# A change to a kernel

A Trainium2 kernel in Tile. Each change is traced through the code before it is run; then its result is given, and at the end why.

## The inputs

From the reference program:

~~~python
D_MODEL = 1024
BATCH = 1
SEQ = 512
DEPTH = 1
PLE_DIM = 256
NORM_EPS = 1e-6
DA_HEADS = 4
DA_HEAD_DIM = 64
DA_V_DIM = 2 * DA_HEAD_DIM
DA_QK = DA_HEADS * 2 * DA_HEAD_DIM
DA_WIDTH = DA_HEADS * DA_V_DIM
DA_IN_WIDTH = 2 * DA_QK + DA_WIDTH
ROPE_THETA = 500000.0
ROT_DIM = DA_HEAD_DIM // 4
Q_BLOCK = 128
RW_HEAD = 64
RW_WIDTH = D_MODEL - DA_WIDTH
RW_HEADS = RW_WIDTH // RW_HEAD
DECAY_LORA = 64
AAA_LORA = 64
GATE_LORA = 128
RW_IN_WIDTH = 3 * RW_WIDTH + DECAY_LORA + AAA_LORA + GATE_LORA
RW_GN_EPS = 64e-5
IN_WIDTH = DA_IN_WIDTH + RW_IN_WIDTH
PEER_HEADS = 8
N_KEYS = 128
N_EXPERTS = N_KEYS * N_KEYS
PEER_TOPK = 16
PEER_QDIM = 256
PEER_HALF = PEER_QDIM // 2
TOKEN_BLOCK = 128
kernel_name = "hymba_diffattn_rwkv7_peer_block"
~~~

The reference program's inputs, by name, type and shape:

~~~text
x: float32 [1, 512, 1024]
p: float32 [1, 1, 512, 256]
positions: int32 [1, 512]
norm_mix_g: float32 [1, 1024]
w_in: float32 [1, 1024, 3328]
lam_q1: float32 [1, 64]
lam_k1: float32 [1, 64]
lam_q2: float32 [1, 64]
lam_k2: float32 [1, 64]
da_subln_g: float32 [1, 128]
rw_mu: float32 [1, 1792]
rw_w0: float32 [1, 512]
rw_w_up: float32 [1, 64, 512]
rw_a0: float32 [1, 512]
rw_a_up: float32 [1, 64, 512]
rw_g_up: float32 [1, 128, 512]
rw_k_k: float32 [1, 512]
rw_k_a: float32 [1, 512]
rw_r_k: float32 [1, 8, 64]
rw_ln_g: float32 [1, 512]
rw_ln_b: float32 [1, 512]
w_out: float32 [1, 1024, 1024]
norm_ffn_g: float32 [1, 1024]
peer_w_q: float32 [1, 1024, 2048]
peer_sub_keys: float32 [1, 8, 2, 128, 128]
peer_u: float32 [1, 16384, 1024]
peer_v: float32 [1, 16384, 1024]
norm_ple_g: float32 [1, 1024]
ple_gate_w: float32 [1, 1024, 1024]
ple_proj_w: float32 [1, 256, 1024]
norm_final_g: float32 [1024]
~~~

## The kernel

This version passes the check below. Parts that the changes do not touch are left out, as marked.

~~~python
import math
from contextlib import ExitStack
import numpy as np
import concourse.bass as bass
import concourse.tile as tile
from concourse import mybir
F32 = mybir.dt.float32
F32R = mybir.dt.float32r
F16 = mybir.dt.float16
I32 = mybir.dt.int32
U32 = mybir.dt.uint32
AF = mybir.ActivationFunctionType
OP = mybir.AluOpType
AX = mybir.AxisListType
PSUM = bass.MemoryType.PSUM
T = 512
D = 1024
NB = 4
KC = 8
RW0 = 1536
LORA0 = 3072
NEG = -3.0e38
MASK = -2.0 ** 127
EPS = 1e-6
LAM_INIT = 0.8 - 0.6 * math.exp(-0.3 * 0)
EXPH = math.exp(-0.5)
NKEY = 128
WEAVE = (0, (1, 1, 1, 1, 1, 1, 0, 0), (1, 1, 1, 1, 1, 1, 0, 0), (1, 1, 1, 1, 1, 1, 0, 0), (1, 1, 1, 1, 1, 1, 0, 0))
PACE = (0, 0, 4, 0)
SUMJ = 3
MARK = "r"
DAP = 4
STEPS = 4
DA0 = (1, (0,))
PLE0 = (0, 1, 2, 3, 4, 5, 6, 7)
PLE1 = (1, (0,))
DA1 = (3, (0, 1))
def bcast_row(ap, n):
    return bass.AP(tensor=ap.tensor, offset=ap.offset, ap=[[0, 128], [1, n]])
def by_row(ap):
    return bass.AP(tensor=ap.tensor, offset=ap.offset, ap=[[512, 4], [2048, 32], [1, 512]])
class Kernel:
    def __init__(self, tc, a, dbg=None):
        self.tc, self.nc, self.a = tc, tc.nc, a
        self.dbg = dbg or {}
        self.flip = 0
    def debug(self, name, src, dst=None):
        if name in self.dbg:
            self.nc.sync.dma_start(self.a[name] if dst is None else dst, src)
    def setup(self, base, wp):
        nc = self.nc
        self.wp = wp
        self.ident = base.tile([128, 128], F32, name="ident")
        nc.gpsimd.memset(self.ident, 1.0)
        nc.gpsimd.affine_select(self.ident, self.ident, pattern=[[1, 128]], base=0, channel_multiplier=-1,
                                compare_op=OP.is_equal, fill=0.0)
        self.eps = base.tile([128, 1], F32, name="eps")
        nc.vector.memset(self.eps, EPS)
    def pool(self, ctx, name, bufs=1, **kw):
        if kw.get("space") != bass.MemoryType.DRAM:
            kw["reuse_waits"] = "tile"
        return ctx.enter_context(self.tc.tile_pool(name=name, bufs=bufs, **kw))
    def load_bcast(self, pool, name, n, **kw):
        t = pool.tile([128, n], F32, name="b_" + name, **kw)
        self.nc.sync.dma_start(t, bcast_row(self.a[name], n))
        return t
    def rsqrt(self, pool, x, cols, name):
        nc = self.nc
        half = pool.tile([128, cols], F32, name=name + "h")
        nc.vector.tensor_scalar(half, x, -0.5, None, op0=OP.mult)
        bits = pool.tile([128, cols], I32, name=name + "i")
        nc.vector.tensor_scalar(bits, x.bitcast(I32), 1, None, op0=OP.logical_shift_right)
        guess = pool.tile([128, cols], I32, name=name)
        nc.vector.tensor_scalar(guess, bits, -1.0, float(0x5F3759DF), op0=OP.mult, op1=OP.add)
        y, t = guess.bitcast(F32), bits.bitcast(F32)
        for _ in range(3):
            nc.vector.tensor_tensor(t, y, half, op=OP.mult)
            nc.vector.tensor_tensor(t, t, y, op=OP.mult)
            nc.vector.scalar_tensor_tensor(y, t, 1.5, y, op0=OP.add, op1=OP.mult)
        return y
    def rstd(self, pool, ss, n, eps, cols=1, name="rs"):
        r = pool.tile([128, cols], F32, name=name + "m")
        self.nc.vector.tensor_scalar(r, ss, 1.0 / n, eps, op0=OP.mult, op1=OP.add)
        return self.rsqrt(pool, r, cols, name)
    def behind(self, i, first):
        self.tc.add_manual_dep(i.ins, first.ins.name, mybir.DependencyInfo(
            mybir.DependencyClass.NoSync, mybir.DependencyReason.DATA), reason="order")
    def squares(self, scr, h, ss):
        self.behind(self.nc.scalar.activation(scr, h, AF.Square, accum_out=ss), self.last_hi)
    def rms(self, r, ss):
        nc = self.nc
        nc.scalar.activation(r, ss, AF.Sqrt, bias=self.eps, scale=1.0 / D)
        nc.vector.reciprocal(r, r)
    def split_later(self, hi, lo, src, eng=None, g=None):
        nc = self.nc
        eng = eng or nc.vector
        if g is not None and eng is nc.gpsimd:
            eng.tensor_scalar(src, src, g, None, op0=OP.mult)
            g = None
        self.last_hi = nc.scalar.activation(hi, src, AF.Copy, **({} if g is None else {"scale": g}))
        def rest():
            if g is None:
                n = src.shape[-1]
                step = n // 4 if eng is nc.gpsimd and len(src.shape) == 2 and n == D else n
                for c in range(0, n, step):
                    s = (slice(None),) * (len(src.shape) - 1) + (slice(c, c + step),)
                    self.last_lo = eng.tensor_tensor(lo[s], src[s], hi[s].bitcast(F32), op=OP.subtract)
            else:
                self.last_lo = eng.scalar_tensor_tensor(lo, src, g, hi.bitcast(F32), op0=OP.mult, op1=OP.subtract)
        return rest
    def split(self, *args, **kw):
        self.split_later(*args, **kw)()
    def transpose_split(self, psum, xn, hi, lo, t0=0, k_to=0, tag="tp"):
        nc = self.nc
        nk = xn.shape[1] // 128
# ... lines 116 to 122 left out
    def fetch(self, src, pattern=None):
        raw = self.wp.tile([128, D], F32, name="wraw", tag="raw", bufs=3)
# ... lines 125 to 130 left out
    def halves_of(self, n):
        whi = self.wp.tile([128, D], F32R, name="whi", tag="hi", bufs=2)
        wlo = self.wp.tile([128, D], F32R, name="wlo", tag="lo", bufs=2)
        return whi[:, :n], wlo[:, :n]
    def halves(self, raw, eng=None):
# ... lines 136 to 138 left out
    def stream(self, w, c0, n, nk=KC, eng=None, g=None):
        for k in range(0, nk, 2):
            raw = self.fetch(w[k * 128:(k + 2) * 128, c0:c0 + n].rearrange("(k p) n -> p k n", k=2))
            if g is None:
# ... lines 143 to 145 left out
            for j in range(2):
                s = slice(j * n, (j + 1) * n)
                if g is not None:
                    self.split(hi[:, s], lo[:, s], raw[:, s], eng, g[:, k + j:k + j + 1])
                yield k + j, hi[:, s], lo[:, s]
# ... lines 151 to 153 left out
    def proj_steps(self, psum, hi, lo, w, c0, n, consume, nk=KC, eng=None, g=None, among={}):
        nc = self.nc
        accs = [psum.tile([128, 512], F32, name=f"acc{b}", tag="acc", bufs=4) for b in range(NB)]
        for k, whi, wlo in self.stream(w, c0, n, nk, eng, g):
# ... lines 158 to 165 left out
            if k < nk - 1:
                yield
        for b in range(NB):
            consume(b, accs[b][:, :n])
        yield
    def resident(self, pool, w, ks, eng=None, g=None):
        out = []
        for k in ks:
# ... lines 174 to 179 left out
            self.split(hi, lo, raw, eng[k % len(eng)] if eng else None, None if g is None else g[:, k:k + 1])
            out.append((hi, lo))
        return out
    def proj_block(self, psum, hi, lo, w, consume, bufs=4):
        for e in range(2):
            self.proj_parts(psum, [(hi, lo, e)], w, [lambda ps: consume(e, ps)], bufs)
    def proj_parts(self, psum, parts, w, consumers, bufs=4):
        nc = self.nc
        outs = [psum.tile([128, 512], F32, name="accr", tag="acc", bufs=bufs) for _ in parts]
# ... lines 189 to 197 left out
    def mixer_consts(self, pool):
# ... lines 199 to 220 left out
        full = self.p2("mask", [128, 2, 128])
# ... lines 222 to 341 left out
    def p2(self, name, shape=(128, 512), dt=F32):
        return self.pages.tile(list(shape), dt, name=name, tag="p2", bufs=32)
    def p4(self, name, shape=(128, 1024), dt=F32):
        return self.pages.tile(list(shape), dt, name=name, tag="p4", bufs=12)
    def shift_group(self, rs, alloc, g0, n):
# ... lines 347 to 349 left out
        mu = self.p2("mu")
        nc.sync.dma_start(mu[:, :n], bcast_row(self.a["rw_mu"][:, g0:g0 + n], n))
        def consume(b, ps):
            zt[b] = self.p2("z")
# ... lines 354 to 357 left out
        def shift(b):
            z, zp = zt[b], self.p2("zp")
# ... lines 360 to 371 left out
    def rw_keys(self, k):
        nc, sm, p2 = self.nc, self.small, self.p2
        kk = p2("kk")
        self.behind(nc.vector.tensor_mul(kk, k, self.k_k), self.last_lo)
        sq = p2("ksq")
# ... lines 377 to 384 left out
    def rw_prepare(self, b, psum, r, k, v, kk, lx, st):
        nc = self.nc
        ident, sm, p2, p4 = self.ident, self.small, self.p2, self.p4
# ... lines 388 to 398 left out
        st["lg"] = sm.tile([128, 128], F32, name="lg", bufs=NB)
# ... lines 400 to 402 left out
        sw = p2("sw")
# ... lines 404 to 406 left out
        aa = p2("aa")
# ... lines 408 to 410 left out
        e_in, e_inv, e_ex, e_end = p2("e_in"), p2("e_inv"), p2("e_ex"), p2("e_end")
# ... lines 412 to 421 left out
        st["pc"] = sm.tile([128, 4, 4], F32, name="pcc", bufs=NB)
        nc.scalar.activation(st["pc"], pp, AF.Exp)
        yield
        ka = p2("ka")
# ... lines 426 to 433 left out
        yield
        be, kt = p2("be"), p2("kt")
# ... lines 436 to 440 left out
        st["bonus"] = sm.tile([128, 8], F32, name="bonus", bufs=NB)
        bh, kh = aa, k2
        nc.vector.tensor_mul(bh, aa, e_end)
        self.anchor = nc.vector.tensor_mul(kh, k2, e_end)
        nc.sync.dma_start(by_row(self.d_bh[b]), bh)
        nc.sync.dma_start(by_row(self.d_kh[b]), kh)
        yield
        nc.vector.tensor_reduce(st["bonus"], bon.rearrange("p (h i) -> p h i", h=8), axis=AX.X, op=OP.add)
        art = p4("art", [128, 4, 2, 128])
        bet, ktt = p2("beT"), p2("ktT")
        st["rtT"] = p2("rtT", [128, 4, 128])
        for src, dst in ((be, bet), (al, art[:, :, 0, :]), (rt, art[:, :, 1, :]), (kt, ktt)):
            pt = psum.tile([128, 4, 128], F32, name="ptr", tag="tp")
            for m in range(4):
                nc.tensor.transpose(pt[:, m, :], src[:, m * 128:(m + 1) * 128], ident)
            if dst is bet or dst is ktt:
                nc.scalar.activation(dst, pt.rearrange("p m t -> p (m t)"), AF.Copy)
            else:
                nc.scalar.activation(dst, pt, AF.Copy)
                if src is rt:
                    self.anchor = nc.vector.tensor_copy(st["rtT"], pt)
        yield
        st["ab"] = self.diagonal(psum, bet, art, "ab")
        yield
        for c in range(4):
            ad = self.ad[b // 2]
            dst = bass.AP(tensor=ad.tensor, offset=ad.offset + (b % 2 * 32 + c * 8) * 1024,
                          ap=[[32, 32], [1024, 8], [1, 32]])
            nc.sync.dma_start(dst, st["ab"][32 * c:32 * c + 32, :, 0, :])
        ak = self.diagonal(psum, ktt, art, "ak")
        yield
        for x, dram in ((0, self.d_xg[b][:, 512:1024]), (1, self.d_yk[b])):
            pg = psum.tile([128, 8, 64], F32, name="pg", tag="mm")
            for h in range(8):
                for c in range(4):
                    q = slice(32 * c, 32 * c + 32)
                    nc.tensor.matmul(pg[q, h, :], ak[q, h, x, :], v[q, h * 64:h * 64 + 64], start=True, stop=True)
            g = p2("akv")
            nc.scalar.activation(g, pg.rearrange("p h v -> p (h v)"), AF.Copy)
            nc.sync.dma_start(dram, g)
            yield
    def corners(self):
        return [(i % 2, (i // 2 + 2 * (i % 2)) % 4) for i in range(8)]
    def diagonal(self, psum, lhs, art, name):
        nc = self.nc
        ps = [psum.tile([128, 4, 2, 32], F32, name="psA", tag="mm") for s in range(2)]
        for m in range(4):
            for s, c in self.corners():
                q, d = slice(64 * s, 64 * s + 64), slice(32 * c, 32 * c + 32)
                nc.tensor.matmul(ps[s][d, m, :, :], lhs[q, m * 128 + 32 * c:m * 128 + 32 * c + 32], art[q, m, :, d],
                                 start=True, stop=True)
        a = self.p2(name, [128, 8, 2, 32])
        for s in range(2):
            self.anchor = nc.vector.tensor_tensor(
                a[:, s:8:2, :, :], ps[s], self.mask2[:, None, :, :].to_broadcast([128, 4, 2, 32]), op=OP.mult)
        return a
    def rw_solve(self, half):
        nc = self.nc
        u = self.p4("sol_u", [128, 32, 32])
        x, pr = (self.p2(y, [128, 16, 32]) for y in ("sol_x", "sol_p"))
        uf, xf = (y.rearrange("p s t -> p (s t)") for y in (u, x))
        nc.gpsimd.memset(x, 0.0)
        for par in range(2):
            q = slice(64 * par, 64 * par + 64)
            nc.sync.dma_start(uf[q], self.ad[half])
            nc.gpsimd.memset(xf[q, par:512:34], 1.0)
        nc.gpsimd.memset(uf[:, 0:1024:33], 1.0)
        for t in range(1, 32):
            n, m = (t + 1) // 2, t + 1
            self.behind(nc.vector.tensor_tensor(pr[:, :n, :m], x[:, :n, :m],
                                                u[:, None, :m, t].to_broadcast([128, n, m]), op=OP.mult), self.anchor)
            nc.vector.tensor_reduce(x[:, :n, t], pr[:, :n, :m], axis=AX.X, op=OP.add)
            yield
        td = self.td[half]
        for par in range(2):
            dst = bass.AP(tensor=td.tensor, offset=td.offset + 32 * par, ap=[[1024, 64], [64, 16], [1, 32]])
            nc.sync.dma_start(dst, x[64 * par:64 * par + 64])
    def rw_solved(self, b, st, post, psum):
        nc = self.nc
        tt = self.p4("tt", [128, 8, 128])
        nc.gpsimd.memset(tt, 0.0)
        for c in range(4):
            q = slice(32 * c, 32 * c + 32)
            td = self.td[b // 2]
            src = bass.AP(tensor=td.tensor, offset=td.offset + (b % 2 * 32 + c * 8) * 1024,
                          ap=[[32, 32], [1024, 8], [1, 32]])
            nc.sync.dma_start(tt[q, :, 32 * c:32 * c + 32], src)
        xg = self.p4("xg", [128, 2, 512])
        nc.sync.dma_start(xg.rearrange("p x c -> p (x c)"), self.d_xg[b])
        st["bh"], st["yk"] = self.p2("bhr"), self.p2("ykr")
        nc.sync.dma_start(st["bh"], by_row(self.d_bh[b]))
        nc.sync.dma_start(st["yk"], self.d_yk[b])
        st["bk"], st["uv"] = self.p4("bk", [128, 4, 4, 64]), self.p4("uv", [128, 4, 4, 64])
        for par in range(2):
            o = 64 * par
            for dst, x in ((st["bk"][o:o + 32], self.d_bh[b]), (st["bk"][o + 32:o + 64], self.d_kh[b]),
                           (st["uv"][o + 32:o + 64], self.d_v[b])):
                nc.sync.dma_start(dst.rearrange("p c m i -> p (c m) i"), bass.AP(tensor=x.tensor, offset=x.offset + o,
                                                                                 ap=[[2048, 32], [128, 16], [1, 64]]))
        wu = post.tile([128, 2, 8, 64], F32, name="wu", bufs=2)
        for q in range(2):
            ps = psum.tile([128, 4, 2, 64], F32, name="pwu", tag="mm")
            for h in range(4):
                d = slice((4 * q + h) * 64, (4 * q + h) * 64 + 64)
                nc.tensor.matmul(ps[:, h, :, :], tt[:, 4 * q + h, :], xg[:, :, d], start=True, stop=True)
            nc.scalar.activation(wu[:, :, 4 * q:4 * q + 4, :], ps.rearrange("p h x v -> p x h v"), AF.Copy)
        st["wu"] = wu
        for c in range(4):
            for par in range(2):
                nc.sync.dma_start(st["uv"][64 * par:64 * par + 32, c], wu[32 * c:32 * c + 32, 1, par::2, :])
        mt = self.p4("mt", [128, 4, 4, 64])
        for c in range(4):
            q = slice(32 * c, 32 * c + 32)
            pm = psum.tile([128, 4, 96], F32, name="pmt", tag="mm")
            for h in range(8):
                m, o = h // 2, slice(64 * (h % 2), 64 * (h % 2) + 64)
                nc.tensor.matmul(pm[o, m, 0:64], wu[q, 0, h, :], st["bh"][q, h * 64:h * 64 + 64],
                                 start=True, stop=True)
            for h in range(8):
                m, o = h // 2, slice(64 * (h % 2), 64 * (h % 2) + 64)
                nc.tensor.matmul(pm[o, m, 64:96], wu[q, 0, h, :], st["ab"][q, h, 1, :], start=True, stop=True)
            nc.scalar.activation(mt[:, c, :, :], pm[:, :, 0:64], AF.Copy)
            nc.vector.tensor_tensor(st["rtT"][:, :, q], pm[:, :, 64:96], st["rtT"][:, :, q], op=OP.add)
        st["mt"] = mt
        st["rp"] = st["rtT"]
    def rw_states(self, b, st, s_in, psum):
        nc = self.nc
        st["s"] = []
        s = s_in
        for c in range(4):
            st["s"].append(s)
            if b == NB - 1 and c == 3:
                break
            ps = psum.tile([128, 4, 64], F32, name="pst", tag="tp")
            last = s is None
            for h in range(8):
                m, o = h // 2, 64 * (h % 2)
                nc.tensor.matmul(ps[o:o + 64, m, :], st["bk"][o:o + 64, c, m, :], st["uv"][o:o + 64, c, m, :],
                                 start=(m == 0), stop=last and m == 3, skip_group_check=True)
            new = self.p2("state", [128, 4, 64])
            if s is None:
                nc.vector.tensor_copy(new, ps)
            else:
                for h in range(8):
                    m, o = h // 2, 64 * (h % 2)
                    nc.tensor.matmul(ps[o:o + 64, m, :], st["mt"][o:o + 64, c, m, :], s[o:o + 64, m, :],
                                     start=False, stop=(m == 3), skip_group_check=True)
                nc.vector.tensor_tensor(new, s, st["pc"][:, :, c, None].to_broadcast([128, 4, 64]), op=OP.mult)
                nc.vector.tensor_tensor(new, ps, new, op=OP.add)
            s = new
            yield
        st["after"] = s
    def rw_out(self, b, st, psum, out):
        nc = self.nc
        sm = self.small
        p3 = psum.tile([128, 512], F32, name="plg", tag="mm")
        nc.tensor.matmul(p3, st["lg"], self.g_up, start=True, stop=True)
        g = self.p2("rwg")
        nc.scalar.activation(g, p3, AF.Copy)
        bv = self.p2("bv", [128, 8, 64])
        nc.gpsimd.tensor_tensor(bv, st["v"].rearrange("p (h v) -> p h v", h=8),
                                st["bonus"][:, :, None].to_broadcast([128, 8, 64]), op=OP.mult)
        bvf = bv.rearrange("p h v -> p (h v)")
        nc.gpsimd.tensor_tensor(bvf, bvf, self.ln_b, op=OP.add)
        y = self.p2("y", [128, 8, 64])
        yk = st["yk"].rearrange("p (h v) -> p h v", h=8)
        py = [psum.tile([128, 4, 64], F32, name="py", tag="mm") for par in range(2)]
        for m in range(4):
            for par, c in self.corners():
                q = slice(32 * c, 32 * c + 32)
                nc.tensor.matmul(py[par][q, m, :], st["ab"][q, 2 * m + par, 1, :], st["wu"][q, 1, 2 * m + par, :],
                                 start=(m == 0), stop=st["s"][c] is None and m == 3, skip_group_check=True)
        for m in range(4):
            for par, c in self.corners():
                s = st["s"][c]
                if s is None:
                    continue
                o, q = slice(64 * par, 64 * par + 64), slice(32 * c, 32 * c + 32)
                nc.tensor.matmul(py[par][q, m, :], st["rp"][o, m, q], s[o, m, :], start=False,
                                 stop=(m == 3), skip_group_check=True)
        for par in range(2):
            nc.vector.tensor_tensor(y[:, par:8:2, :], py[par], yk[:, par:8:2, :], op=OP.add)
        mean = sm.tile([128, 8], F32, name="mean")
# ... lines 624 to 626 left out
        sq = self.p2("ysq", [128, 8, 64])
# ... lines 628 to 652 left out
        hi, lo = zT
# ... lines 654 to 659 left out
    def da_block(self, b, qT, kT, vs, psum, out):
# ... lines 661 to 664 left out
        st = sm.tile([128, 4, 4], F32, name="sm")
        for h in range(4):
            pq = self.p4("pexp", [128, 2, 512])
            p = [pq[:, 0], pq[:, 1]]
            ps = [psum.tile([128, 512], F32, name="psS", tag="acc", bufs=4) for c in range(2)]
# ... lines 670 to 689 left out
            if h % 2 == 0:
                ah2 = self.p4("ah", [128, 2, 4, 128])
# ... lines 692 to 694 left out
            yield
        po = psum.tile([128, 4, 128], F32, name="po", tag="acc", bufs=4)
        ss = sm.tile([128, 4], F32, name="oss")
        r0 = sm.tile([128, 4], F32, name="osr")
        nc.vector.reciprocal(r0, st[:, 2, :])
        for h in range(4):
            for kb in range(b + 1):
                nc.tensor.matmul(po[:, h, :], av[h][:, kb, :], vs[kb][:, h * 128:h * 128 + 128],
                                 start=(kb == 0), stop=(kb == b))
        sq = self.p2("osq", [128, 4, 128])
        nc.scalar.activation(sq, po, AF.Square)
        nc.vector.tensor_reduce(ss, sq, axis=AX.X, op=OP.add)
        for _ in range(2):
            nc.vector.tensor_mul(ss, ss, r0)
        r = self.rstd(sm, ss, 128, EPS, cols=4, name="ors")
        nc.vector.tensor_mul(r, r, r0)
        for h in range(4):
            nc.vector.scalar_tensor_tensor(out[:, h * 128:h * 128 + 128], po[:, h, :], r[:, h:h + 1], self.subln,
                                           op0=OP.mult, op1=OP.mult)
    def ple_proj(self, psum):
        a = self.a
        w = [self.halves(self.fetch(a["ple_proj_w"][k * 128:(k + 1) * 128, :]), self.nc.gpsimd) for k in range(2)]
        hi, lo = (self.p4(f"p{x}", [128, 2, T], F32R) for x in ("hi", "lo"))
        raw = self.fetch(a["pT"].rearrange("(k p) t -> p k t", k=2))
        self.split(*(x.rearrange("p k t -> p (k t)") for x in (hi, lo)), raw, self.nc.gpsimd)
        yield
        for b in range(NB):
            s = slice(b * 128, b * 128 + 128)
            for e in range(2):
                def eat(ps):
                    o = self.p2("pp")
                    self.nc.scalar.activation(o, ps, AF.Copy)
                    self.nc.sync.dma_start(self.pd[b][:, 512 * e:512 * e + 512], o)
                self.proj_parts(psum, [(hi[:, :, s], lo[:, :, s], e)], w, [eat])
                yield
    def mixers(self, ocat_pool, psum):
        tc, nc, a = self.tc, self.nc, self.a
        w = a["w_in"]
        with ExitStack() as ctx:
            dram = self.pool(ctx, "mx_dram", space=bass.MemoryType.DRAM)
            self.ad = [dram.tile([64, 1024], F32, name=f"ad{i}") for i in range(2)]
            self.td = [dram.tile([64, 1024], F32, name=f"td{i}") for i in range(2)]
            self.d_xg = [dram.tile([128, 1024], F32, name=f"d_xg{b}") for b in range(NB)]
            self.d_bh, self.d_kh, self.d_v, self.d_yk = ([dram.tile([128, 512], F32, name=f"d_{x}{b}") for b in range(NB)]
                                               for x in ("bh", "kh", "v", "yk"))
            cpool = self.pool(ctx, "mx_const")
            self.small = self.pool(ctx, "mx_small", 2)
            c1 = ExitStack()
            act = self.pool(c1, "mx_act", side="right")
            hi = act.tile([128, KC, T], F32R, name="uhi")
            lo = act.tile([128, KC, T], F32R, name="ulo")
            g = cpool.tile([128, KC], F32, name="g_mix")
            nc.sync.dma_start(g, a["norm_mix_gT"])
            rs = cpool.tile([128, NB], F32, name="r_mix")
            self.pages = self.pool(ctx, "mx_pages")
            ssx = cpool.tile([128, NB], F32, name="ss_mix")
            def columns(k):
                xt = self.p4("xt", [128, 2, T])
                nc.sync.dma_start(xt, a["xT"][k * 128:(k + 2) * 128, :].rearrange("(k p) t -> p k t", k=2))
                self.split(hi[:, k:k + 2], lo[:, k:k + 2], xt)
            def square(b):
                x = self.p4("xb")
                nc.sync.dma_start(x, a["x"][b * 128:b * 128 + 128, :])
                self.squares(x, x, ssx[:, b:b + 1])
            def row_scales():
                self.rms(rs, ssx)
            p2, p4 = self.p2, self.p4
            zs = {}
            columns(0)
            begin = {0: [lambda: columns(2)], 2: [lambda: columns(4)], 4: [lambda: columns(6)],
                     6: [lambda b=b: square(b) for b in range(NB)] + [lambda: self.mixer_consts(cpool)],
                     7: [row_scales]}
            for tag, c0, n in (("k", 512, 512), ("l", 1536, 256), ("r", 0, 512), ("v", 1024, 512)):
                z, consume = self.shift_group(rs, (lambda: self.small.tile([128, 256], F32, name="zsl", bufs=NB))
                                              if tag == "l" else (lambda: p2("zs")), c0, n)
                self.proj(psum, hi, lo, w, RW0 + c0, n, consume, g=g, among={} if zs else begin)
                zs[tag] = z
                if tag == MARK:
                    self.mark = self.last_hi
            self.rope_tables(cpool, cpool)
            self.lambdas(cpool)
            zd, qT, kT, vs = {}, {}, [[p4(f"kT{x}{i}", [128, 2, T], F32R) for i in range(2)]
                                  for x in ("hi", "lo")], {}
            def eat_z(b, ps):
                zd[b] = p2("z")
                nc.scalar.activation(zd[b], ps, AF.Copy, scale=rs[:, b:b + 1])
            def eat_v(b, ps):
                vs[b] = p2("dav")
                nc.scalar.activation(vs[b], ps, AF.Copy, scale=rs[:, b:b + 1])
            sts = [{} for b in range(NB)]
            solve = self.rw_solve(0)
            def projections():
                for i, eat in enumerate((eat_z, eat_z, eat_v)):
                    yield from self.proj_steps(psum, hi, lo, w, 512 * i, 512, eat, g=g)
                    for b in range(NB) if i < 2 else ():
                        if i == 0:
                            qT[b] = [p2(f"qT{x}", [128, 4, 128], F32R) for x in ("hi", "lo")]
                        self.da_prepare(b, zd[b], kT if i else qT[b], psum)
                        if b % DAP == DAP - 1:
                            yield
            ahead = projections()
            for _ in range(WEAVE[0]):
                next(ahead, None)
            for b in range(NB):
                for i, _ in enumerate(self.rw_prepare(b, psum, zs["r"][b], zs["k"][b], zs["v"][b],
                                                      self.rw_keys(zs["k"][b]), zs["l"][b], sts[b])):
                    for _ in range(PACE[b]):
                        next(solve, None)
                    for _ in range(WEAVE[1 + b][i % len(WEAVE[1 + b])]):
                        next(ahead, None)
            for _ in ahead:
                pass
            c1.close()
            ocat = [ocat_pool.tile([128, D], F32, name=f"ocat{b}") for b in range(NB)]
            ocat_pool.first = [ocat_pool.tile([128, KC, 128], F32R, name=f"o{x}0") for x in ("hi", "lo")]
            post = self.pool(ctx, "mx_post", side="right")
            self.late_consts(cpool)
            def rw():
                s = None
                for b in range(NB):
                    self.rw_solved(b, sts[b], post, psum)
                    yield
                    yield from self.rw_states(b, sts[b], s, psum)
                    s = sts[b]["after"]
                    self.rw_out(b, sts[b], psum, ocat[b][:, 512:1024])
                    yield
            def da():
                for b in range(NB):
                    yield from self.da_block(b, qT[b], kT, vs, psum, ocat[b][:, 0:512])
            for _ in solve:
                pass
            solve, rw, da, ple = self.rw_solve(1), rw(), da(), self.ple_proj(psum)
            for i in range(-(-31 // STEPS)):
                if i in PLE0:
                    next(ple, None)
                for _ in range(STEPS):
                    next(solve, None)
                next(rw, None)
                if i % DA0[0] in DA0[1]:
                    next(da, None)
            for i, _ in enumerate(rw):
                if i % PLE1[0] in PLE1[1]:
                    next(ple, None)
                if i % DA1[0] in DA1[1]:
                    next(da, None)
            for x in (da, ple):
                for _ in x:
                    pass
            return ocat
    def out_proj(self, ocat, first, h, ss, psum):
        nc, a = self.nc, self.a
        with ExitStack() as ctx:
            act = self.pool(ctx, "op_act")
            w = self.resident(act, a["w_out"], range(2), (nc.vector, nc.gpsimd))
            for b in range(NB):
                nc.sync.dma_start(h[b], a["x"][b * 128:b * 128 + 128, :])
            T_of, eats = {}, {}
            for b in range(NB):
                T_of[b] = first if b == 0 else [act.tile([128, KC, 128], F32R, name=f"o{x}{b}") for x in ("hi", "lo")]
                self.transpose_split(psum, ocat[b][:, 0:512], *T_of[b], tag="mm")
                self.transpose_split(psum, ocat[b][:, 512:1024], *T_of[b], k_to=4, tag="mm")
                if b == 1:
                    w += self.resident(act, a["w_out"], range(2, KC), (nc.vector, nc.gpsimd))
                def eat(b, e, ps):
                    d = slice(512 * e, 512 * e + 512)
                    nc.vector.tensor_tensor(h[b][:, d], ps, h[b][:, d], op=OP.add)
                    scr = act.tile([128, 512], F32, name="sqo", bufs=2)
                    nc.scalar.activation(scr, h[b][:, d], AF.Square, accum_out=ss[:, b, e:e + 1])
                if b:
                    parts = [(x, e) for x in ((0, 1) if b == 1 else (b,)) for e in range(2)]
                    for ps in ([parts] if b == 1 else [[p] for p in parts]):
                        self.proj_parts(psum, [(*T_of[x], e) for x, e in ps], w,
                                        [lambda acc, x=x, e=e: eat(x, e, acc) for x, e in ps])
    def top16(self, tmp, src, n, vals, idx):
        nc = self.nc
        nc.vector.max(vals[:, 0:8], src)
        nc.vector.max_index(idx[:, 0:8], vals[:, 0:8], src)
        rest = tmp.tile([128, n], F32, name=f"rest{n}", bufs=2)
        nc.vector.match_replace(rest, vals[:, 0:8], src, NEG)
        nc.vector.max(vals[:, 8:16], rest)
        nc.vector.max_index(idx[:, 8:16], vals[:, 8:16], rest)
    def retrieve(self, hi, lo, pool):
        tc, nc, a = self.tc, self.nc, self.a
        self.sels = []
        ids = [pool.tile([128, 8, 16], F32, name=f"ids{b}") for b in range(NB)]
        best = [pool.tile([128, 8, 16], F32, name=f"best{b}") for b in range(NB)]
        runs, n = [], 0
        for i, ni, nj in ((0, 1, 16), (1, 1, 8), (2, 1, 5), (3, 1, 4), (4, 1, 3), (5, 3, 2), (8, 8, 1)):
            runs.append((i, ni, nj, n))
            n += ni * nj
        with ExitStack() as ctx:
            qp = self.pool(ctx, "q_t", 2)
            tmp = self.pool(ctx, "q_tmp", 2)
            sc = self.pool(ctx, "q_sc", 2, space=PSUM)
            keys = qp.tile([128, 16, 128], F32, name="keys", bufs=1)
            nc.sync.dma_start(keys, a["sub_keys"])
            num = qp.tile([128, n], F16, name="num", bufs=1)
            nc.gpsimd.iota(num, pattern=[[1, n]], base=0, channel_multiplier=0,
                           allow_small_or_imprecise_dtypes=True)
            with ExitStack() as c2:
                psum = self.pool(c2, "q_psum", 4, space=PSUM)
                for cg in range(4):
                    accs = [psum.tile([128, 512], F32, name=f"accq{j}", tag="acc") for j in range(4)]
                    for k, whi, wlo in self.stream(a["peer_w_q"], cg * 512, 512, eng=nc.gpsimd if cg else nc.vector):
                        for j in range(4):
# ... lines 900 to 940 left out
        for i, ni, nj, at in runs:
# ... lines 942 to 971 left out
    def peer(self, outer, acc0, hdram, rp, hi, lo, xn0, u2, close):
# ... lines 973 to 982 left out
        with ExitStack() as ctx:
# ... lines 984 to 1000 left out
            def hidden(c, psum, among=()):
# ... lines 1002 to 1010 left out
                if c < AHEAD:
                    g = rp.tile([128, D], F32, name="row", bufs=ROWS)[:, :NT]
                else:
                    g = cp.tile([128, NT], F32, name="gelu", bufs=3)
# ... lines 1015 to 1019 left out
            def recall(c):
                if c < AHEAD:
                    cs[c] = cp.tile([128, NT], F32, name="gelu", bufs=3)
# ... lines 1023 to 1059 left out
            for b in range(1, NB):
# ... lines 1061 to 1064 left out
                it = rp.tile([128, D], F32, name="row", bufs=ROWS)[:, :NT].bitcast(I32)
# ... lines 1066 to 1113 left out
            def combine(c, psum, among=()):
                vhi, vlo = weights.pop(("V", c))
                chi, clo = cs.pop(c)
                for b in range(NB - 1):
# ... lines 1118 to 1121 left out
                    for lhs, rhs in ((chi, vhi), (chi, vlo), (clo, vhi)):
                        for e in range(2):
                            nc.tensor.matmul(outs[b, e], lhs[:, s], rhs[:, 512 * e:512 * e + 512],
                                             start=(c == 0 and rhs is vhi and lhs is chi),
                                             stop=(c == NKEY - 1 and lhs is clo))
# ... lines 1127 to 1136 left out
            def issue(upto):
                while state["issued"] < min(upto, len(queue)):
# ... lines 1139 to 1142 left out
                    row = rp.tile([128, D], F32, name="row", bufs=ROWS)
# ... lines 1144 to 1172 left out
            with tc.manual_schedule():
# ... lines 1174 to 1183 left out
                for i in range(AHEAD, len(ticks)):
                    kind, n = ticks[i]
                    fetch((ticks + [("T", k) for k in range(3)])[i + 3])
                    if i + 3 >= len(ticks):
                        r = rp.tile([128, D], F32, name="row", bufs=ROWS)
# ... lines 1189 to 1221 left out
    def tail(self, psum, h, outs, first, g, begun):
        tc, nc, a = self.tc, self.nc, self.a
        with ExitStack() as ctx:
# ... lines 1225 to 1239 left out
            hs = [first] + [[act.tile([128, KC, 128], F32R, name=f"t{x}{b}") for x in ("hi", "lo")]
                            for b in range(1, NB)]
# ... lines 1242 to 1245 left out
                w[k] = [act.tile([128, D], F32R, name=f"g{x}{k}") for x in ("hi", "lo")]
# ... lines 1247 to 1251 left out
            def squares(b):
                ssb = tmp.tile([128, 1], F32, name="ss")
                nc.scalar.activation(tmp.tile([128, D], F32, name="sqs", bufs=1), h[b], AF.Square, accum_out=ssb)
# ... lines 1255 to 1319 left out
    def build(self):
        nc, a = self.nc, self.a
        with ExitStack() as ctx:
# ... lines 1323 to 1329 left out
                def tile(s, *args, **kw):
                    s.pool = s.pool or self.pool(octx, "ocat", side="right")
                    return s.pool.tile(*args, **kw)
# ... lines 1333 to 1344 left out
            g = self.load_bcast(inp, "norm_ffn_g", D, bufs=1)
# ... lines 1346 to 1423 left out
~~~

## The check

Each version is built for the chip and then run in the instruction-level simulator with its race detector on. The run must end, and the outputs must be finite and agree with the reference within bounds. A version can fail by a data race, a semaphore race, a deadlock, NaN or inf, wrong values, a read of memory that it has not written, or a refusal by the build. The simulator fills memory that was never written with NaN and refuses most reads of bytes that still belong to an earlier tile. Tile gives a tile its slot at its first write; tiles of one tag take their slots in the order in which the code first writes them, while other ready work may be reordered; a deadlock over slots is found when the kernel is built.

## Change 1, to the kernel above

~~~diff
--- before.py
+++ after.py
@@ -30,6 +30,7 @@
 SUMJ = 3
 MARK = "r"
 DAP = 4
+SOLVED0 = (3, 0)
 STEPS = 4
 DA0 = (1, (0,))
 PLE0 = (0, 1, 2, 3, 4, 5, 6, 7)
@@ -527,7 +528,10 @@
             nc.sync.dma_start(tt[q, :, 32 * c:32 * c + 32], src)
         xg = self.p4("xg", [128, 2, 512])
         nc.sync.dma_start(xg.rearrange("p x c -> p (x c)"), self.d_xg[b])
-        st["bh"], st["yk"] = self.p2("bhr"), self.p2("ykr")
+        if post is None:
+            st["bh"], st["yk"] = (lambda x: (x[:, 0], x[:, 1]))(self.p4("bhyk", [128, 2, 512]))
+        else:
+            st["bh"], st["yk"] = self.p2("bhr"), self.p2("ykr")
         nc.sync.dma_start(st["bh"], by_row(self.d_bh[b]))
         nc.sync.dma_start(st["yk"], self.d_yk[b])
         st["bk"], st["uv"] = self.p4("bk", [128, 4, 4, 64]), self.p4("uv", [128, 4, 4, 64])
@@ -537,7 +541,7 @@
                            (st["uv"][o + 32:o + 64], self.d_v[b])):
                 nc.sync.dma_start(dst.rearrange("p c m i -> p (c m) i"), bass.AP(tensor=x.tensor, offset=x.offset + o,
                                                                                  ap=[[2048, 32], [128, 16], [1, 64]]))
-        wu = post.tile([128, 2, 8, 64], F32, name="wu", bufs=2)
+        wu = self.p4("wu0", [128, 2, 8, 64]) if post is None else post.tile([128, 2, 8, 64], F32, name="wu", bufs=2)
         for q in range(2):
             ps = psum.tile([128, 4, 2, 64], F32, name="pwu", tag="mm")
             for h in range(4):
@@ -800,6 +804,8 @@
                                                       self.rw_keys(zs["k"][b]), zs["l"][b], sts[b])):
                     for _ in range(PACE[b]):
                         next(solve, None)
+                    if (b, i) == SOLVED0:
+                        self.rw_solved(0, sts[0], None, psum)
                     for _ in range(WEAVE[1 + b][i % len(WEAVE[1 + b])]):
                         next(ahead, None)
             for _ in ahead:
@@ -812,8 +818,9 @@
             def rw():
                 s = None
                 for b in range(NB):
-                    self.rw_solved(b, sts[b], post, psum)
-                    yield
+                    if b:
+                        self.rw_solved(b, sts[b], post, psum)
+                        yield
                     yield from self.rw_states(b, sts[b], s, psum)
                     s = sts[b]["after"]
                     self.rw_out(b, sts[b], psum, ocat[b][:, 512:1024])
~~~

### Trace

1. The diff, hunk by hunk.
- `SOLVED0 = (3, 0)`: a constant.
- `bhr`/`ykr`: when `post is None`, two p2 tiles become one p4 tile `bhyk` [128, 2, 512].
- `wu`: when `post is None`, it moves from pool `mx_post` to p4 tile `wu0` [128, 2, 8, 64].
- Prepare loop: at block 3, i = 0, `rw_solved(0, sts[0], None, psum)` is called, using PSUM tag "mm".
- `rw()`: block 0 skips `rw_solved` and its yield, so every later stage comes one `next(rw)` earlier.

2. Is `td[0]` complete when the early call reads it? `PACE = (0, 0, 4, 0)` advances `solve` only in block 2. The printed yields of `rw_prepare` are: after `pcc`, before `be`, after the `kh` DMA, after the transposes, after `ab`, after `ak`, and two in the x loop. That is 8, and 8 × 4 = 32 calls. Calls 1 to 31 run t = 1..31, and call 32 writes `self.td[half]` for both parities. The call at (3, 0) comes later in program order, so Tile orders its read behind those DMAs. `ad[0]` came from blocks 0 and 1. This closes.

3. Are the other inputs of block 0 written? `d_bh`, `d_kh`, `d_yk` and `d_xg[:, 512:1024]` are written by printed lines of `rw_prepare(0)`. `st["ab"]` and `st["rtT"]` are set there as well. The writers of `d_v` and of the left half of `d_xg` are in omitted lines, and the diff does not touch them. Block 0 finished long before block 3, so the new position reads nothing before its writer.

4. Shapes and engines. A p4 slot is 1024 fp32 per partition. `bhyk` is 2 × 512 = 1024 and `wu0` is 2 × 8 × 64 = 1024, so both fit. `x[:, 0]` is [128, 512], as DMA `by_row` and the slice `st["bh"][q, h*64:...]` need. `wu0` is written by ScalarE from PSUM in fp32 and read by TensorE and DMA from SBUF. `uv` rows o..o+32 come from `wu`, and rows o+32..o+64 from `d_v`. Every row is filled. The change adds no space.

5. p4 slots (12) at the early call. `kT` holds 4 slots. In `projections`, each of the first two blocks takes 8 steps plus one yield (`DAP = 4`). The weave gives 6 per prepare block, 18 by the end of block 2, so `kT` is written by then. `rw_solved(0)` takes `tt`, `xg`, `bhyk`, `bk`, `uv`, `wu0`, `mt`, giving 4 + 7 = 11. `sol_u` of half 0 ends with t = 31. The slots fit here. After `pwu`, `tt` and `xg` go free.

6. What stays live into the final loop? `bk` and `uv` are read by `rw_states(0)` up to c = 3, and so is `mt`. `bhyk` carries `yk`, read in `rw_out(0)`. `wu0` is read in `rw_out(0)`. That is 5, plus `kT` 4 = 9. `art` of block 3 is finished by its `ak` and goes free.

7. Final loop, i = 0, in p4 order. `next(ple)` allocates `phi`, `plo`, live until its block b = 3: 11. `next(solve)` allocates `sol_u` of half 1, live until t = 31 at i = 7: 12. `next(rw)` runs state c = 0, with no p4 tile. `next(da)` asks for `pexp`, the 13th. The earliest slots to come free are `bk`, `uv`, `mt`, and they need state c = 3, issued at i = 3. Can that work pass the blocked `pexp`?

8. States use PSUM tag "tp" and p2 tile `state`, so p4 does not block them directly. The p2 order matters. At i = 1, `next(ple)` writes `pp` once, then state c = 1. At i = 2 it is `pp` once and then state c = 2. Each `pp` needs an `accr` tile, tag "acc", bufs 4, shared with `psS` of `da_block`.

9. The acc order by hand.
- i = 0: `psS` ×2 (h = 0). The lines that read it are left out, but the printed `p = [pq[:, 0], pq[:, 1]]` indicates that its contents go into `pexp`. With `pexp` blocked, both slots stay held.
- i = 1: `accr` (b = 0, e = 0) takes one of the other two and drains to `pp`. Then `psS` ×2 (h = 1) take the other two slots, and their `pexp` is queued behind the first.
- i = 2: `accr` (b = 0, e = 1) finds all 4 acc slots held. Its `pp` cannot be written, and state c = 2 is behind that `pp` in tag p2.

The cycle is: `pexp` h = 0 waits for `bk`/`uv`/`mt`; they wait for state c = 3; that waits for state c = 2, `pp`, `accr`, `psS` h = 0, and `pexp` h = 0.

10. Why does the count not close the passing code in the same way? There, `wu` is in `post` and `bhr`/`ykr` are in p2. At i = 0 p4 holds 4 + 2 + 1 + `tt`, `xg`, `bk`, `uv`, `mt` = 12. `tt` and `xg` go free, leaving 10, so `pexp` and `ah` of h = 0 fit. At h = 2 `pexp` still gets slot 12. `psS` of h = 2 drains, and at most the two of h = 3 stay held. That leaves two acc slots for `ple`, so `pp` and state c = 3 at i = 4 go through. The count agrees with `bufs=12`.

11. Could another release break the new cycle? `sol_u` needs t = 31, whose vector steps need no new p2 tile. `sol_x` and `sol_p` are first written at i = 0, before the `pp` tiles. By `self.behind(..., self.anchor)` the steps are ordered behind prepare work that is already done, so solve(1) might run ahead to t = 31 and free `sol_u`. That is real: the steps at i = 1..7 depend only on themselves. One slot then comes free and `pexp` h = 0 gets it.

12. With that one slot, `pexp` h = 0 proceeds but `ah` h = 0 is next in p4 order and needs a 13th slot. `pexp` h = 0 stays held if `ah` is made from it, and `pexp` h = 1 is behind `ah`. `psS` h = 0 drains, while `psS` h = 1 holds two. `accr` (b = 0, e = 1) passes at i = 2. Then `psS` h = 2 takes the last two acc slots, `accr` (b = 1, e = 0) at i = 3 blocks, and its `pp` stands ahead of state c = 3. `bk`, `uv` and `mt` stay held, and `phi`/`plo` wait for `ple` too. The cycle closes one iteration later.

13. Weighing. Data order, initialisation and shapes hold. The fault is the two extra long-lived p4 tiles, `bhyk` and `wu0`, beside `ple`, `sol_u` and `kT`. With acc and p2 orders interleaved as printed, a slot deadlock is the forecast, found at build. The omitted lines of `da_block` leave some doubt.

Verdict before the run: it deadlocks (chance of passing: 17 in 100).

### Result

The version deadlocked.

~~~text
DeadlockException: Deadlock detected!
Tile whi_4602 (needed by I-4604, InstActivation from kernel.py::101) is waiting for a slot of tag 'hi' of pool 'weights' (bufs=2); all of that tag's slots are held by whi_2789, whi_2798.
Tile py_3074 (needed by I-3076, InstMatmult from kernel.py::615) is waiting for a slot of tag 'mm' of pool 'mx_psum' (bufs=2); all of that tag's slots are held by plg_3065, py_3073.
Tile pexp_2843 (needed by I-2855, InstActivation from kernel.py::685) is waiting for a slot of tag 'p4' of pool 'mx_pages' (bufs=12); all of that tag's slots are held by bhyk_2318, bk_2321, kThi0_979, kThi1_980, kTlo0_981, kTlo1_982, mt_2350, phi_2805, plo_2806, sol_u_2814, uv_2322, wu0_2329.
Tile wraw_4655 (needed by I-4656, InstDMACopy from kernel.py::129) is waiting for a slot of tag 'raw' of pool 'weights' (bufs=3); all of that tag's slots are held by wraw_4600, wraw_4606, wraw_4649.
Tile accr_2926 (needed by I-2927, InstMatmult from kernel.py::194) is waiting for a slot of tag 'acc' of pool 'mx_psum' (bufs=4); all of that tag's slots are held by psS_2844, psS_2845, psS_2905, psS_2906.
If the tiles on a line above must be live at the same time, raise bufs= for their tag or give some of them another tag.
  line 1427, in kernel: with tile.TileContext(nc) as tc:
~~~

## Trying a fix

Step 9 found this: pexp_2843 lacks a p4 slot beside bhyk_2318 and wu0_2329, while psS_2844, psS_2845, psS_2905 and psS_2906 stop accr_2926. Both added tiles must leave p4 before pexp: yk reloads into p2 and wu0 moves to `post`, since bufs=13 costs space.

~~~diff
--- before.py
+++ after.py
@@ -530,9 +530,9 @@
         nc.sync.dma_start(xg.rearrange("p x c -> p (x c)"), self.d_xg[b])
         if post is None:
-            st["bh"], st["yk"] = (lambda x: (x[:, 0], x[:, 1]))(self.p4("bhyk", [128, 2, 512]))
+            st["bh"] = self.p4("bhr0")[:, 0:512]
         else:
             st["bh"], st["yk"] = self.p2("bhr"), self.p2("ykr")
+            nc.sync.dma_start(st["yk"], self.d_yk[b])
         nc.sync.dma_start(st["bh"], by_row(self.d_bh[b]))
-        nc.sync.dma_start(st["yk"], self.d_yk[b])
         st["bk"], st["uv"] = self.p4("bk", [128, 4, 4, 64]), self.p4("uv", [128, 4, 4, 64])
         for par in range(2):
@@ -822,4 +822,10 @@
                         self.rw_solved(b, sts[b], post, psum)
                         yield
+                    else:
+                        sts[0]["yk"] = p2("ykr")
+                        nc.sync.dma_start(sts[0]["yk"], self.d_yk[0])
+                        wu = post.tile([128, 2, 8, 64], F32, name="wu", bufs=2)
+                        nc.gpsimd.tensor_copy(wu[:, 1], sts[0]["wu"][:, 1])
+                        sts[0]["wu"] = wu
                     yield from self.rw_states(b, sts[b], s, psum)
                     s = sts[b]["after"]
~~~

At the first `pexp`, p4 then holds four `kT`, `bk`, `uv`, `mt`, `phi`, `plo` and `sol_u`: ten, so `pexp` and `ah` make twelve, as in the passing code. Only plane 1 of `wu` is read later. The p2 list gains one `ykr` where the passing code took two tiles. The risk is the rest of `rw()`, which still runs one step earlier: block 1 needs five p4 tiles at i = 5, and left-out p2 users may matter. Chance of passing: 77 in 100.

The patched version passed the check.

The version builds and gives right outputs, which agrees with the hand count of ten p4 slots besides `pexp` and `ah`; a passing run prints no holders, and the patched version was not run on a chip. It cures the slot cycle and keeps the early call, at the cost of one copy of plane 1 of `wu0`. "Both added tiles must leave p4" is unproven: no run moved one alone. `bhr0` still uses p4, but is freed early. The doubt about left-out p2 users did not come true.

## Why change 1 failed

The deciding rule is the check's slot rule: a tile gets its slot at its first write, and tiles of one tag are first written in code order, so a blocked first write holds back those behind it. The link through `pp` and `state` in p2 is likely; the message prints no p2 line. Before the change, `wu` in `post` and `bhr`/`ykr` in p2 left p4 room for `pexp` and `ah`.

On a chip. The build stops while the instructions are being ordered, so no program exists and nothing reaches a chip.

The trace in hindsight. Steps 7 and 9 decided it. Step 11 is false at "One slot then comes free and `pexp` h = 0 gets it": `sol_u` is still a holder in the message and `pexp` still waits. The message does not say why the solve had not released it. The step's ground, that the steps at i = 1..7 depend only on themselves, is therefore not safe either: each step is also placed behind `self.anchor`, and left-out lines may set it. Step 12 is false at "The cycle closes one iteration later": it rests on that release, and the h = 0 and h = 1 pairs of `psS` hold acc, so the cycle closes at i = 2. Steps 9 and 12 lean on left-out lines of `da_block` for the readers of `psS` and for `ah`. The message settles the doubt about `psS`; step 12's guess about `ah` stays open.

To carry over. When a call is moved earlier and its long-lived tiles go to a shared tag, count that tag's holders at the next consumer's first request. Then follow the blocked tile through the first-write order of the other tags (here acc and p2) to the last reader of a holder.
